# A change to a kernel

A Trainium2 kernel in raw Bass for eight cores. Each change is traced through the code before it is run; then its result is given, and at the end why.

## The inputs

From the reference program:

~~~python
D_MODEL = 1024
BATCH = 1
SEQ = 2048
DEPTH = 1
N_MIXERS = 2
ATTN_HEADS = 16
ATTN_KV_HEADS = 2
ATTN_HEAD_DIM = 64
WINDOW = 128
BLOCK = 128
ATTN_QKV_WIDTH = (ATTN_HEADS + 2 * ATTN_KV_HEADS) * ATTN_HEAD_DIM
MLSTM_HEADS = 8
MLSTM_QK_DIM = 64
MLSTM_V_DIM = 128
CHUNK = 64
MLSTM_IN_WIDTH = MLSTM_HEADS * (2 * MLSTM_QK_DIM + 2 * MLSTM_V_DIM) + 2 * MLSTM_HEADS
D_FF = 2816
CONV_WIDTH = 3
PLE_DIM = 256
LN_EPS = 1e-5
ALPHA = (2.0 * DEPTH) ** 0.25
BETA = (8.0 * DEPTH) ** -0.25
kernel_name = "hybrid_swa_sink_mlstm_convffn_deepnorm"
N_ATTN_LAYERS = _n_layers_of(0)
N_MLSTM_LAYERS = _n_layers_of(1)
_drawn_inputs = setup_inputs
def setup_inputs(seed: int = 0) -> dict:
    key = jax.random.key(seed)
    ks = jax.random.split(key, 24)
    nrm = lambda k, shape: jax.random.normal(k, shape, jnp.float32)
    NA, NM = N_ATTN_LAYERS, N_MLSTM_LAYERS
    f_bias = jnp.broadcast_to(jnp.linspace(3.0, 6.0, MLSTM_HEADS, dtype=jnp.float32), (NM, MLSTM_HEADS))
    mlstm_b_gates = jnp.concatenate(
        [0.1 * nrm(ks[8], (NM, MLSTM_HEADS)), f_bias + 0.1 * nrm(ks[9], (NM, MLSTM_HEADS))], axis=-1)
    return {
        "x": nrm(ks[0], (BATCH, SEQ, D_MODEL)),
        "p": nrm(ks[1], (DEPTH, BATCH, SEQ, PLE_DIM)),
        "attn_w_qkv": nrm(ks[2], (NA, D_MODEL, ATTN_QKV_WIDTH)) * D_MODEL ** -0.5,
        "attn_b_qkv": 0.02 * nrm(ks[3], (NA, ATTN_QKV_WIDTH)),
        "attn_sinks": 0.5 * nrm(ks[4], (NA, ATTN_HEADS)),
        "attn_w_o": nrm(ks[5], (NA, ATTN_HEADS * ATTN_HEAD_DIM, D_MODEL)) * (ATTN_HEADS * ATTN_HEAD_DIM) ** -0.5 * BETA,
        "mlstm_w_in": nrm(ks[6], (NM, D_MODEL, MLSTM_IN_WIDTH)) * D_MODEL ** -0.5,
        "mlstm_b_gates": mlstm_b_gates,
        "mlstm_w_out": nrm(ks[7], (NM, MLSTM_HEADS * MLSTM_V_DIM, D_MODEL)) * (MLSTM_HEADS * MLSTM_V_DIM) ** -0.5 * BETA,
        "ln1_g": 1.0 + 0.02 * nrm(ks[10], (DEPTH, D_MODEL)),
        "ln1_b": 0.02 * nrm(ks[11], (DEPTH, D_MODEL)),
        "ffn_w_up": nrm(ks[12], (DEPTH, D_MODEL, 2 * D_FF)) * D_MODEL ** -0.5,
        "ffn_conv_w": nrm(ks[13], (DEPTH, CONV_WIDTH, 2 * D_FF)) * CONV_WIDTH ** -0.5,
        "ffn_conv_b": 0.02 * nrm(ks[14], (DEPTH, 2 * D_FF)),
        "ffn_w_down": nrm(ks[15], (DEPTH, D_FF, D_MODEL)) * D_FF ** -0.5 * BETA,
        "ple_w": nrm(ks[16], (DEPTH, PLE_DIM, D_MODEL)) * PLE_DIM ** -0.5,
        "ple_gate_w": nrm(ks[17], (DEPTH, D_MODEL, D_MODEL)) * D_MODEL ** -0.5,
        "ple_gate_b": 0.02 * nrm(ks[18], (DEPTH, D_MODEL)),
        "ln2_g": 1.0 + 0.02 * nrm(ks[19], (DEPTH, D_MODEL)),
        "ln2_b": 0.02 * nrm(ks[20], (DEPTH, D_MODEL)),
    }
def setup_inputs(seed=0):
    import zlib
    import numpy as np
    out = dict(_drawn_inputs(seed))
    spreads = {}
    factors = {'attn_b_qkv': 5.879,
     'attn_sinks': 5.822,
     'ln1_g': 2.987,
     'ln1_b': 2.894,
     'ffn_conv_b': 6.984,
     'ple_gate_b': 64.0,
     'ln2_g': 8.07,
     'ln2_b': 8.379}
    for name, (base, spread) in spreads.items():
        noise = np.random.default_rng([zlib.crc32(name.encode()), seed]).standard_normal(out[name].shape)
        drawn = base * np.exp(spread * noise) if base else spread * noise
        out[name] = __import__('jax').numpy.asarray(drawn.astype(out[name].dtype))
    for name, factor in factors.items():
        out[name] = (out[name] * factor).astype(out[name].dtype)
    return out
~~~

## The kernel

This version passes the check below. Parts that the changes do not touch are left out, as marked.

~~~python
from contextlib import ExitStack
import numpy as np
import concourse.bass as bass
from concourse import mybir
F32 = mybir.dt.float32
F32R = mybir.dt.float32r
ALU = mybir.AluOpType
ACT = mybir.ActivationFunctionType
P = 128
CORES = 8
SEQ, D = 2048, 1024
HEADS, KV, HD = 16, 2, 64
PAIRS = HEADS // KV
FF, PLE = 2816, 256
WINDOW, CONV = 128, 3
KT = D // P
NF = FF // P
HALF = 512
TOK = SEQ // CORES
TB = TOK // P
HALO = CONV - 1
NQ = HALO + TOK
NK = WINDOW + NQ
HK = HALO + P
HR = HALO * PAIRS
ALPHA = 2.0 ** 0.25
EPS = 1e-5
# ... lines 28 to 36 stand in the diff
EARLY = KT // 2 + 1
# ... lines 38 to 44 stand in the diff
RESIDUAL = [(half, b, part) for half in range(2) for b in range(2) for part in range(3)]
C_CONV = 0
# ... lines 47 to 50 left out
C_BV = C_BK + 1
C_END = C_BV + 1
# ... lines 53 to 73 stand in the diff
               "uu": lambda i: w_up[2 * i + 1], "d": lambda i: w_down[i]}
    with ExitStack() as ctx:
# ... lines 76 to 85 left out
        def new(name, shape, dt=F32):
            return nc.alloc_sbuf_tensor_at(name, shape, dt, offset=room(size(shape)))
        def share(*tensors):
            place = room(max(sum(size(s) for _, s, _ in ts) for ts in tensors))
            made = []
            for ts in tensors:
                o = place
                for name, shape, dt in ts:
                    made.append(nc.alloc_sbuf_tensor_at(name, shape, dt, offset=o))
                    o += size(shape)
            return made
        raw = [new(f"raw{i}", [P, 1024]) for i in range(RAW)]
        split = [[new(f"w{i}{part}", [P, 1024], F32R) for part in ("h", "l")] for i in range(SPLIT)]
        x_raw = new("x_raw", [P, KT, NK])
        xh, xl, x1h, x1l = share([("xh", [P, KT, NK], F32R), ("xl", [P, KT, NK], F32R)],
                                 [("x1h", [P, KT, NQ], F32R), ("x1l", [P, KT, NQ], F32R)])
        qh, ql, g2_b, b2_b, gelu0, gelu1, acth0, acth1, acth2, acth3, actl0, actl1, actl2, actl3, tap0, tap1 = share(
            [("qh", [P, PAIRS, NQ], F32R), ("ql", [P, PAIRS, NQ], F32R)],
# ... lines 104 to 110 stand in the diff
        xs, x1s, qs, os_ = (xh, xl), (x1h, x1l), (qh, ql), (oh, ol)
        acts = ((acth0, actl0), (acth1, actl1), (acth2, actl2), (acth3, actl3))
# ... lines 113 to 120 left out
        g1_b, b1_b, gate_bb = new("g1_b", [P, D]), new("b1_b", [P, D]), new("gate_bb", [P, D])
        cols, table = new("cols", [P, C_END]), new("table", [P, T_END])
        hal = new("hal", [P, H_END])
        ident, ones = new("ident", [P, P]), new("ones", [P, P])
# ... lines 125 to 127 left out
        rden, rden_b = new("rden", [P, 2, TB, KV]), new("rden_b", [P, 2, TB, KV, HD])
        rdenT = new("rdenT", [P, TOK])
# ... lines 130 to 135 stand in the diff
        hz, hsq = new("hz", [P, KT, HALO]), new("hsq", [P, KT, HALO])
        mhalf = new("mhalf", [P, HALO])
        stats, mv = new("stats", [P, TB, KT, 6]), new("mv", [P, TB, 2])
        rstd, shift = new("rstd", [P, TB, 1]), new("shift", [P, TB, 1])
        bank = [ctx.enter_context(nc.psum_tensor(f"bank{i}", [P, HALF], F32)) for i in range(8)]
        def sem(name):
            return ctx.enter_context(nc.semaphore(name))
# ... lines 143 to 149 left out
        rows1_in, rows2_in = sem("rows1_in"), sem("rows2_in")
        w_hi, w_lo_gp, w_lo_ve, w_used = sem("w_hi"), sem("w_lo_gp"), sem("w_lo_ve"), sem("w_used")
# ... lines 152 to 155 left out
        q_sum, q_hi, q_lo = sem("q_sum"), sem("q_hi"), sem("q_lo")
        qk_ps, logits_ok, exps_ok, rden_ok = sem("qk_ps"), sem("logits_ok"), sem("exps_ok"), sem("rden_ok")
        esink_ok, prob_turned, probT_ok = sem("esink_ok"), sem("prob_turned"), [sem("probT_ok0"), sem("probT_ok1")]
        rden_spread, h_read = sem("rden_spread"), sem("h_read")
        pv_ps, rden_turned, rdenT_ok, o_ok, o_hi, o_lo = (sem("pv_ps"), sem("rden_turned"), sem("rdenT_ok"), sem("o_ok"),
                                                          sem("o_hi"), sem("o_lo"))
        hq_zero, hq_ok = sem("hq_zero"), sem("hq_ok")
# ... lines 163 to 170 stand in the diff
        hz_ps, hz_mean, hz_sq, hz_sum, hz_hi, hz_lo = (sem("hz_ps"), sem("hz_mean"), sem("hz_sq"), sem("hz_sum"), sem("hz_hi"),
                                                        sem("hz_lo"))
        gate_ps, gate_sum, gate_sig, resid, rows1_ok = (sem("gate_ps"), sem("gate_sum"), sem("gate_sig"), sem("resid"),
                                                        sem("rows1_ok"))
        resid_in = sem("resid_in")
        tapg_ok, tapu_ok, convg_ok, gelu_ok = sem("tapg_ok"), sem("tapu_ok"), sem("convg_ok"), sem("gelu_ok")
# ... lines 177 to 191 stand in the diff
            return bank[f % 2 * 2 + (kind == "uu")]
        def added_by(f):
            return sum(part > 0 for _, _, part in RESIDUAL[:max(0, f - SUMS_FROM + 1)])
# ... lines 195 to 200 stand in the diff
            return (w_lo_ve, lows_before(u + 1, True)) if low_on_vector(u) else (w_lo_gp, lows_before(u + 1, False))
        def blocks(w):
            return w[:, :].rearrange("p (k m) -> p k m", k=KT)
        def f32(ap):
            return ap.bitcast(F32)
        block = ctx.enter_context(nc.Block())
        @block.sync
        def _(sp):
            def load(u):
# ... lines 210 to 215 stand in the diff
            def load_early(u, first, end):
                kind, n = ORDER[u]
                s = slice(early_part(u, first).start, early_part(u, end - 1).stop)
                sp.dma_start(raw[u][:, s], weights[kind](n)[:, s]).then_inc(early_in[u][first], 16)
            def load_x(first, end):
                sp.dma_start(x_raw[:, first:end, :], xT[:, first:end, :]).then_inc(x_in[first], 16)
# ... lines 222 to 237 left out
            sp.dma_start(table[:, 0:T_QS], tables[:, 0:T_QS]).then_inc(table_in, 16)
            load(EARLY + 1)
            sp.dma_start(p_raw[:, :, :], pT_in[:, :, :]).then_inc(p_in, 16)
            load(EARLY + 2)
            sp.dma_start(cols[:, 0:C_G1], columns[:, 0:C_G1]).then_inc(conv_in, 16)
            for u in range(EARLY + 3, UNIT["o", 0]):
# ... lines 244 to 249 stand in the diff
            for row, to in ((ln2_g, g2_b), (ln2_b, b2_b)):
                sp.dma_start(to[:, :], row[0, :].partition_broadcast(P)).then_inc(rows2_in, 16)
            for u in range(UNIT["ug", 1], len(ORDER)):
                load(u)
            for i, (b, first, end) in enumerate(OUT_PARTS):
                sp.wait_ge(y_ve, i + 1)
                sp.dma_start(out[b, :, first:end], y[:, b, first:end]).then_inc(stored, 16)
            sp.wait_ge(stored, 16 * len(OUT_PARTS))
        @block.tensor
        def _(pe):
            def mm3(o, a, b, start, stop):
# ... lines 261 to 272 stand in the diff
            def first_units():
                outs = (bank[B_K][:, 0:NK], q_bank(0)[:, 0:NQ], bank[B_V][:, 0:NK])
# ... lines 275 to 286 left out
            def tokens(x, first, n):
                return [lambda k, i=i: x[i][:, k, first:first + n] for i in range(2)]
# ... lines 289 to 313 left out
            def turn_v():
                pe.wait_ge(v_sum, 1)
                pe.wait_ge(ident_ok, 1)
                for i in range(TB + 1):
                    pe.transpose(bank[B_VT][:, i * P:(i + 1) * P], v_tmp[:, HALO + i * P:HALO + (i + 1) * P], ident[:, :])
                pe.transpose(bank[B_VT][0:HALO, HALF - P:HALF], v_tmp[:, 0:HALO], ident[:, :]).then_inc(v_turned, 1)
# ... lines 320 to 325 stand in the diff
                        for h in range(KV):
                            last = pe.transpose(bank[B_PT[b]][:, (2 * kt + h) * P:(2 * kt + h + 1) * P],
                                                prob[:, b, h, kt * P:(kt + 1) * P], ident[:, :])
                    last.then_inc(prob_turned, 1)
            def weigh_v(j):
# ... lines 331 to 338 stand in the diff
                    slots = slice(1, 3) if t == 1 else slice(t * 3 // 2, t * 3 // 2 + 1)
                    for h in range(KV):
# ... lines 341 to 343 left out
            def turn_rden(j):
                pe.wait_ge(rden_spread, j + 1)
                for b in range(TB):
                    last = pe.transpose(bank[B_PV[j % 2]][:, TOK + b * P:TOK + (b + 1) * P],
                                        rden_b[:, j % 2, b].rearrange("p h d -> p (h d)"), ident[:, :])
# ... lines 349 to 355 stand in the diff
                                         hqs[a][h * HD:(h + 1) * HD, :],
                                         ks[e][h * HD:(h + 1) * HD, 0:HK],
                                         start=n == 0, stop=n == 2, skip_group_check=True)
                last.then_inc(h_qk, 1)
            def halo_turn_prob():
                pe.wait_ge(h_exp, 1)
                for h in range(KV):
                    pe.transpose(bank[B_H][:, h * HR:(h + 1) * HR], hprob[0:HR, h, HALO:HK], ident[0:HR, 0:HR])
                for h in range(KV):
                    last = pe.transpose(bank[B_H][0:HALO, (KV + h) * HR:(KV + h + 1) * HR], hprob[0:HR, h, 0:HALO],
                                        ident[0:HR, 0:HR])
                last.then_inc(h_turned, 1)
            def halo_weigh_v():
                pe.wait_ge(h_probT, 1)
                for h in range(KV):
                    s = slice(h * HD, (h + 1) * HD)
                    pe.matmul(bank[B_H][0:HR, TOK + h * HD:TOK + (h + 1) * HD], hprobT[:, h, :], v[:, 0, s], start=True, stop=False,
                              skip_group_check=True)
                    last = pe.matmul(bank[B_H][0:HR, TOK + h * HD:TOK + (h + 1) * HD], hprobT_first[0:HALO, h, :], v_first[0:HALO, s],
                                     start=False, stop=True, skip_group_check=True)
                last.then_inc(h_pv, 1)
            def halo_turn_o():
                pe.wait_ge(h_o, 1)
                pe.transpose(bank[B_H][:, 0:HR], ho[0:HR, :], ident[0:HR, 0:HR]).then_inc(h_oT, 1)
            def embed(i, b, k):
                u = UNIT["p", i]
# ... lines 382 to 389 stand in the diff
                if k == 1:
# ... lines 391 to 413 stand in the diff
            def turn_x1(k):
                if k == 1:
                    pe.wait_ge(ple_ok, 2 * TB - 1)
# ... lines 417 to 495 left out
            for j in range(PAIRS - 1):
# ... lines 497 to 504 left out
                        embed(0, 0, k)
                if j >= 1:
# ... lines 507 to 531 stand in the diff
            turn_x1(0)
            turn_x1(1)
            for k in range(KT):
                gates(k)
# ... lines 536 to 542 stand in the diff
                    halo_mean(hsq[:, :, :])
            pe.wait_ge(hz_lo, 1)
# ... lines 545 to 551 left out
        def _(sc):
            def copy(o, i):
                return sc.activation(o, i, ACT.Copy)
            def high(kind, i):
                u = UNIT[kind, i]
                sc.wait_ge(raw_in[u % RAW], 16 * (u // RAW + (u % RAW >= EARLY)))
                if u >= SPLIT:
                    sc.wait_ge(w_used, u - SPLIT + 1)
                copy(split[u % SPLIT][0][:, :], raw[u % RAW][:, :]).then_inc(w_hi, 1)
# ... lines 561 to 583 left out
            def halo_exps():
                sc.wait_ge(h_max, 1)
                for h in range(KV):
                    sc.activation(hprob[0:HR, h, :], hprob[0:HR, h, :], ACT.Exp, scale=hal[0:HR, H_SLOPE + h:H_SLOPE + h + 1],
                                  bias=hbias[0:HR, h:h + 1], accum_out=hden[0:HR, h:h + 1])
                sc.activation(hesink[0:HR, :], hsmx[0:HR, :], ACT.Exp).then_inc(h_exp, 1)
            def prob_out(j):
                sc.wait_ge(prob_turned, j * TB + 1)
                if j >= 1:
                    sc.wait_ge(pv_ps, j)
# ... lines 594 to 600 stand in the diff
                else:
                    sc.wait_ge(*used("p", i))
                copy(ple[:, b, i * HALF:(i + 1) * HALF], bank[B_PLE[i][b]][:, :]).then_inc(ple_ok, 1)
# ... lines 604 to 624 left out
            for j in range(PAIRS):
# ... lines 626 to 630 left out
                    o_high(j - 2)
                exps(j)
# ... lines 633 to 647 stand in the diff
                if j == PAIRS - 2:
# ... lines 649 to 680 stand in the diff
                    sc.wait_ge(hz_sum, 1)
                    copy(x1h[:, :, 0:HALO], hz[:, :, :]).then_inc(hz_hi, 1)
# ... lines 683 to 720 left out
        def _(ve):
            def own():
                ve.drain()
            def low(kind, i):
                u = UNIT[kind, i]
                w = split[u % SPLIT]
                ve.wait_ge(w_hi, u + 1 - EARLY)
                ve.tensor_tensor(w[1][:, :], raw[u % RAW][:, :], f32(w[0][:, :]), ALU.subtract).then_inc(w_lo_ve, 1)
# ... lines 729 to 742 left out
            def logits(j):
                ve.wait_ge(qk_ps, j + 1)
                if j >= 1:
                    ve.wait_ge(prob_turned, TB * j)
                for b in range(TB):
                    for h in range(KV):
                        last = ve.tensor_tensor_reduce(prob[:, b, h, :], bank[B_QK[h]][:, b * 2 * P:(b + 1) * 2 * P],
                                                       table[:, T_DIST + b * 2 * P:T_DIST + (b + 1) * 2 * P],
                                                       -SLOPES[h * PAIRS + j], nsink_b[:, h, j:j + 1],
                                                       ALU.add, ALU.min, negm[:, j % 2, b, h:h + 1])
                    last.then_inc(logits_ok, 1)
# ... lines 754 to 759 left out
            def prob_out(j):
                ve.wait_ge(prob_turned, j * TB + 2)
                if j >= 1:
                    ve.wait_ge(pv_ps, j)
                ve.tensor_copy(probT[:, 2:4].rearrange("p a h q -> p (a h q)"), bank[B_PT[1]][:, :]).then_inc(probT_ok[1], 1)
            def divide_o(j):
                pv = bank[B_PV[j % 2]]
                ve.wait_ge(rdenT_ok, j + 1)
# ... lines 768 to 774 stand in the diff
                ve.tensor_tensor(xl[:, k, :], x_raw[:, k, :], f32(xh[:, k, :]), ALU.subtract).then_inc(x_lo, 1)
# ... lines 776 to 793 left out
            for j in range(PAIRS):
                if j >= 2:
# ... lines 796 to 801 stand in the diff
                        last = ve.tensor_tensor_reduce(hprob[0:HR, h, :], bank[B_HS[h]][0:HR, 0:HK],
# ... lines 803 to 809 stand in the diff
                    low_o(j - 2)
# ... lines 811 to 818 left out
                if j == PAIRS - 1:
                    own()
                    ve.scalar_tensor_tensor(hbias[0:HR, :], hm[0:HR, :], -1.0, hal[0:HR, H_SLOPE:H_SLOPE + KV],
# ... lines 822 to 893 stand in the diff
                                 cols[:, C_B1 + k:C_B1 + k + 1], ALU.mult, ALU.add).then_inc(x1_sum, 1)
# ... lines 895 to 908 left out
            add_x1(0)
# ... lines 910 to 917 stand in the diff
                    add_x1(k + 2)
# ... lines 919 to 922 left out
            ve.tensor_tensor(x1l[:, :, 0:HALO], hz[:, :, :], f32(x1h[:, :, 0:HALO]), ALU.subtract).then_inc(hz_lo, 1)
# ... lines 924 to 951 left out
                old_taps("ug", 0, f, tapg_ok).then_inc(convg_ok, 1)
                old_taps("uu", 1, f, tapu_ok)
# ... lines 954 to 988 left out
        def _(gp):
# ... lines 990 to 995 stand in the diff
            gp.wait_ge(const_ok, 1)
            gp.affine_select(out=ident[:, :], in_=ident[:, :], compare_op=ALU.not_equal, fill=1.0, base=0,
                             pattern=[[-1, P]], channel_multiplier=1).then_inc(ident_ok, 1)
            def lows(first, end):
                for u in range(first, end):
                    if not low_on_vector(u):
                        w = split[u % SPLIT]
                        gp.wait_ge(w_hi, u + 1 - EARLY)
                        gp.tensor_tensor(w[1][:, :], raw[u % RAW][:, :], f32(w[0][:, :]), ALU.subtract).then_inc(w_lo_gp, 1)
# ... lines 1005 to 1009 left out
            def spread_rden(j):
                gp.wait_ge(rden_ok, j + 1)
                gp.tensor_copy(rden_b[:, j % 2], rden[:, j % 2].unsqueeze(3).to_broadcast([P, TB, KV, HD])).then_inc(rden_spread, 1)
            for j in range(PAIRS - 1):
                spread_rden(j)
                if j < PAIRS - 2:
                    lows(UNIT["q", 3] + j, UNIT["q", 4] + j)
# ... lines 1017 to 1028 stand in the diff
                return ap.unsqueeze(1).to_broadcast([P, KT, HALO])
            lows(UNIT["g", 3], UNIT["g", 5])
            gp.wait_ge(hz_mean, 1)
            gp.tensor_tensor(hz[:, :, :], x_raw[:, :, NK - NQ:NK - TOK], per_token(hmean[:, :]), ALU.subtract)
            gp.drain()
            gp.tensor_tensor(hsq[:, :, :], hz[:, :, :], hz[:, :, :], ALU.mult).then_inc(hz_sq, 1)
# ... lines 1035 to 1041 left out
            gp.drain()
            gp.tensor_tensor(hz[:, :, :], hz[:, :, :], per_block(cols[:, C_B1:C_B1 + KT]), ALU.add)
            gp.drain()
            gp.tensor_scalar(hz[:, :, :], hz[:, :, :], table[:, T_REAL:T_REAL + 1], None, ALU.mult).then_inc(hz_sum, 1)
# ... lines 1046 to 1052 stand in the diff
                gp.tensor_tensor(y[:, b, :], y[:, b, :], b1_b[:, :], ALU.add).then_inc(resid, 1)
                lows(UNIT["d", 2 * b + 1], UNIT["d", 2 * b + 2])
            lows(UNIT["d", 2 * TB], len(ORDER))
            for b in range(TB):
                gp.wait_ge(ln2_var, b + 1)
                inverse_deviation(rstd[:, b, :], mv[:, b, 1:2]).then_inc(ln2_rstd, 1)
def halo_and_tokens(a, core, before):
    first = core * TOK - before
# ... lines 1061 to 1064 left out
def shape_tables(core):
# ... lines 1066 to 1068 left out
    table = np.zeros((P, T_END), np.float32)
# ... lines 1070 to 1074 left out
    for j in range(PAIRS):
        for h in range(KV):
# ... lines 1077 to 1082 stand in the diff
        for j in range(PAIRS):
            for h in range(KV):
# ... lines 1085 to 1087 left out
def kernel(**inputs):
# ... lines 1089 to 1095 left out
    first = np.stack([wkv[0], wq[0], wkv[1]]).reshape(len(FIRST), P, KT // 2, 2, P).transpose(2, 1, 3, 0, 4)
# ... lines 1097 to 1099 left out
    columns = np.concatenate([
        conv.transpose(3, 2, 1, 0).reshape(P, -1), a["ln1_g"][0].reshape(KT, P).T, a["ln1_b"][0].reshape(KT, P).T,
# ... lines 1102 to 1108 stand in the diff
        "w_down": a["ffn_w_down"][0].reshape(NF, P, D),
        "columns": columns,
# ... lines 1111 to 1113 left out
    shared = {name: np.ascontiguousarray(value) for name, value in shared.items()}
    maps = []
    for core in range(CORES):
        table, halo = shape_tables(core)
# ... lines 1118 to 1126 stand in the diff
    build(nc, *args, result)
    done = run_bass_kernel_spmd(nc, maps, core_ids=list(range(CORES)))
    return np.concatenate([r["result"].reshape(TOK, D) for r in done.results], axis=0).reshape(1, SEQ, D)
~~~

## The check

Each version is built for the chip and then run in the instruction-level simulator with its race detector on. The run must end, and the outputs must be finite and agree with the reference within bounds. A version can fail by a data race, a semaphore race, a deadlock, NaN or inf, wrong values, a read of memory that it has not written, or a refusal by the build. The simulator fills memory that was never written with NaN and refuses most reads of bytes that still belong to an earlier tile. The race detector takes semaphore waits and drains, with what follows from them, as order. Queue order serves between TensorE's matmuls and transposes, except in the row-tile case below; on another engine it does not order a compute instruction's write after an earlier compute instruction's read, whatever the distance. It also counts as data races, when nothing orders them, two engines on one PSUM bank and 32-partition quadrant, reads included; two matmuls from different row tiles of one tiling mode into one bank and quadrant; and two Pool instructions in which different Q7 cores both read or both write the same 16 partitions, the cores being counted from each operand's start partition. A wait on an engine's compute instruction covers its earlier compute instructions. Most reads of SBUF or PSUM bytes last written under another tensor's name are refused, padding included.

## Change 1, to the kernel above

~~~diff
--- before.py
+++ after.py
@@ -28,9 +28,10 @@
 MASKED = -1e30
 SLOPES = [2.0 ** (-8.0 * (h + 1) / HEADS) for h in range(HEADS)]
 LATE = 4
+O_FIRST = 4
 FIRST = ("k", "q0", "v")
 ORDER = ([("e", t) for t in range(KT // 2)] + [("q", j) for j in range(1, PAIRS)] + [("p", 0)]
-         + [("o", n) for n in range(KT)] + [("p", 1)] + [("g", k) for k in range(KT)] + [("ug", 0), ("uu", 0)]
+         + [("o", j) for j in range(PAIRS)] + [("p", 1)] + [("g", k) for k in range(KT)] + [("ug", 0), ("uu", 0)]
          + [u for f in range(1, NF - LATE + 1) for u in (("ug", f), ("uu", f), ("d", f - 1))]
          + [u for f in range(NF - LATE + 1, NF) for u in (("ug", f), ("uu", f))] + [("d", f) for f in range(NF - LATE, NF)])
 UNIT = {name: u for u, name in enumerate(ORDER)}
@@ -38,7 +39,7 @@
 X_PARTS = [(0, 1), (1, 2), (2, 4), (4, 6), (6, 7), (7, 8)]
 RAW = 6
 SPLIT = 6
-WARM_START, WARM_LN1 = 16, 5
+WARM_START, WARM_LN1 = 16, 2
 ACTS = LATE
 SUMS_FROM = 6
 OUT_PARTS = [(0, 0, HALF), (0, HALF, D), (1, 0, HALF), (1, HALF, HALF + HALF // 2), (1, HALF + HALF // 2, D)]
@@ -53,21 +54,21 @@
 T_DIST = 0
 T_QS = T_DIST + TB * 2 * P
 T_REAL = T_QS + PAIRS
-T_END = T_REAL + 1
+T_SEL = T_REAL + 1
+T_END = T_SEL + 2 * HALO
 H_DIST = 0
 H_SLOPE = H_DIST + HK
 H_INV = H_SLOPE + KV
 H_SINK = H_INV + KV
 H_END = H_SINK + KV
-Z_PARTS = [(0, 4), (4, 6), (6, 7), (7, 8)]
-ZN_PARTS = [(0, 1), (1, 4), (4, 7), (7, 8)]
+ZN_PARTS = [(0, 1), (1, 4), (4, 8)]
 ZN_FIRST = [n for n, _ in ZN_PARTS]
 def low_on_vector(u):
     kind, i = ORDER[u]
-    return (kind == "d" and 1 <= i < NF - LATE) or (kind in ("o", "g") and i % 2 == 1) or (kind, i) == ("ug", 0)
+    return (kind == "d" and 1 <= i < NF - LATE) or (kind in ("o", "g") and i % 2 == 1 and (kind, i) != ("g", 1)) or (kind, i) == ("ug", 0)
 def lows_before(u, vector):
     return sum(low_on_vector(i) == vector for i in range(EARLY, u))
-def build(nc, xT, pT_in, w_first, w_q, w_o, w_ple, w_gate, w_up, w_down, columns, tables, halo_tables, sinks,
+def build(nc, xT, pT_in, w_first, w_q, w_o, w_ple, w_gate, w_up, w_down, x_rows, columns, tables, halo_tables, sinks,
           ln1_g, ln1_b, gate_b, ln2_g, ln2_b, out):
     weights = {"e": lambda i: w_first[i], "q": lambda i: w_q[i - 1], "p": lambda i: w_ple[i],
                "o": lambda i: w_o[i], "g": lambda i: w_gate[i], "ug": lambda i: w_up[2 * i],
@@ -104,7 +105,7 @@
             [("g2_b", [P, D], F32), ("b2_b", [P, D], F32)] + [(f"gelu{i}", [P, TOK], F32) for i in range(2)]
             + [(f"act{part}{i}", [P, TOK], F32R) for part in "hl" for i in range(ACTS)]
             + [(f"tap{i}", [P, TOK], F32) for i in range(2)])
-        oh, ol, zn, gate = share([("oh", [P, PAIRS, NQ], F32R), ("ol", [P, PAIRS, NQ], F32R)],
+        oh, ol, zn, gate = share([("oh", [P, PAIRS, TOK], F32R), ("ol", [P, PAIRS, TOK], F32R)],
                                  [("zn", [P, TB, D], F32), ("gate", [P, TB, D], F32)])
         prob, probT, y = share([("prob", [P, TB, KV, 2 * P], F32), ("probT", [P, 2 * TB, KV, P], F32)],
                                [("y", [P, TB, D], F32)])
@@ -130,6 +131,9 @@
         hprob, hprobT, hprobT_first = new("hprob", [P, KV, HK]), new("hprobT", [P, KV, HR]), new("hprobT_first", [P, KV, HR])
         hqs = [new(f"hq{part}", [P, P], F32R) for part in ("h", "l")]
         ho = new("ho", [P, KV * HD])
+        hoT = new("hoT", [P, PAIRS, 32])
+        hsum = new("hsum", [P, HALF])
+        x_tok = new("x_tok", [P, TB, D])
         hsink, hm, hbias, hsmx, hesink, hden, hrden = (
             new(n, [P, KV]) for n in ("hsink", "hm", "hbias", "hsmx", "hesink", "hden", "hrden"))
         hmean, hvar = new("hmean", [P, HALO]), new("hvar", [P, HALO])
@@ -163,8 +167,9 @@
         h_qk, h_max, h_exp, h_turned, h_probT = sem("h_qk"), sem("h_max"), sem("h_exp"), sem("h_turned"), sem("h_probT")
         h_pv, h_o, h_oT, h_hi, h_lo = sem("h_pv"), sem("h_o"), sem("h_oT"), sem("h_hi"), sem("h_lo")
         ple_ps, ple_ok = sem("ple_ps"), sem("ple_ok")
-        z_ok, z_turned, z_read, ln1_ok, zn_ve, zn_act = sem("z_ok"), sem("z_turned"), sem("z_read"), sem("ln1_ok"), sem("zn_ve"), \
-            sem("zn_act")
+        o_ps, ln1_ok, zn_ve, zn_act, x_tok_in = sem("o_ps"), sem("ln1_ok"), sem("zn_ve"), sem("zn_act"), sem("x_tok_in")
+        halo_used = sem("halo_used")
+        hsum_ok, hz_turned, hz_ok = sem("hsum_ok"), sem("hz_turned"), sem("hz_ok")
         x1_turned, x1_sum, x1_hi, x1_lo = sem("x1_turned"), sem("x1_sum"), sem("x1_hi"), sem("x1_lo")
         ln1_var, ln1_rstd, ln2_var, ln2_rstd, hz_var, hz_rstd = (sem("ln1_var"), sem("ln1_rstd"), sem("ln2_var"),
                                                                  sem("ln2_rstd"), sem("hz_var"), sem("hz_rstd"))
@@ -177,15 +182,15 @@
         prod_ok, act_hi, act_lo, down_ps = sem("prod_ok"), sem("act_hi"), sem("act_lo"), sem("down_ps")
         y_ve, stored = sem("y_ve"), sem("stored")
         B_Q, B_QK, B_PT, B_PV, B_V, B_VT = (0, 1), (2, 3), (4, 5), (6, 7), 6, 7
-        B_K, B_H, B_HS = B_PT[0], 0, (0, 6)
-        B_O, B_X1, B_PLE, B_HALO = (0, 1), (1, 2), ((1, 1), (2, 3)), 3
+        B_K, B_H, B_HS = B_PT[0], 0, (0, B_PT[1])
+        B_WARM, B_X1, B_PLE, B_HALO = 1, (1, 2), ((1, 1), (2, 0)), 3
         def rows_bank(b, half):
             return 4 + 2 * half + b
         def z_rows(b, n, end=None):
             end = end or n + 1
-            if n == KT - 1:
-                return bank[B_O[0]][:, b * P:(b + 1) * P]
             return bank[rows_bank(b, n // 4)][:, n % 4 * P:(n % 4 + end - n) * P]
+        def halo_sums():
+            return bank[B_HALO][:, HALF // 2:HALF // 2 + KT * HALO].rearrange("p (k t) -> p k t", k=KT)
         def q_bank(j):
             return bank[B_Q[(j + 1) % 2]]
         def up_bank(kind, f):
@@ -195,6 +200,8 @@
         def early_part(u, i):
             width = len(FIRST) * P if ORDER[u][0] == "e" else HALF
             return slice(i * width, (i + 1) * width)
+        def raw_of(u):
+            return raw[u % RAW]
         def used(kind, i):
             return w_used, UNIT[kind, i] + 1
         def low_done(u):
@@ -210,6 +217,8 @@
                 kind, i = ORDER[u]
                 if RAW <= u < RAW + EARLY:
                     sp.wait_ge(early_lo, 2 * (u - RAW + 1))
+                elif u >= RAW and ORDER[u - RAW][0] == "o":
+                    sp.wait_ge(halo_used, 1 + ORDER[u - RAW][1] // O_FIRST)
                 elif u >= RAW:
                     sp.wait_ge(*low_done(u - RAW))
                 sp.dma_start(raw[u % RAW][:, :], weights[kind](i)).then_inc(raw_in[u % RAW], 16)
@@ -244,6 +253,8 @@
                 load(u)
             for row, to in ((ln1_g, g1_b), (ln1_b, b1_b), (gate_b, gate_bb)):
                 sp.dma_start(to[:, :], row[0, :].partition_broadcast(P)).then_inc(rows1_in, 16)
+            for b in range(TB):
+                sp.dma_start(x_tok[:, b, :], x_rows[b]).then_inc(x_tok_in, 16)
             for u in range(UNIT["o", 0], UNIT["ug", 1]):
                 load(u)
             sp.wait_ge(*used("o", 0))
@@ -261,12 +272,10 @@
                 pe.matmul(o, a[0], b[0], start=start, stop=False, skip_group_check=True)
                 pe.matmul(o, a[0], b[1], start=False, stop=False, skip_group_check=True)
                 return pe.matmul(o, a[1], b[0], start=False, stop=stop, skip_group_check=True)
-            def stationary(u, o, x, x_ready=None):
+            def stationary(u, o, x):
                 pe.wait_ge(*low_done(u))
                 w = split[u % SPLIT]
                 for k in range(KT):
-                    if x_ready == o_lo and k == PAIRS - 1:
-                        pe.wait_ge(o_lo, PAIRS)
                     last = mm3(o, [blocks(w[i])[:, k, :] for i in range(2)], [x[i](k) for i in range(2)],
                                k == 0, k == KT - 1)
                 last.then_inc(w_used, 1)
@@ -320,6 +329,8 @@
             def turn_prob(j):
                 for b in range(TB):
                     pe.wait_ge(exps_ok, j * TB + b + 1)
+                    if (j, b) == (PAIRS - 1, 1):
+                        pe.wait_ge(h_read, 1)
                     if j >= 1:
                         pe.wait_ge(probT_ok[b], j)
                     for kt in range(2):
@@ -331,8 +342,6 @@
                 pe.wait_ge(v_ok, 1)
                 if j >= 2:
                     pe.wait_ge(o_lo, j - 1)
-                if j == PAIRS - 2:
-                    pe.wait_ge(h_read, 1)
                 for b in range(TB):
                     pe.wait_ge(probT_ok[b], j + 1)
                 for t, first, end in ((1, 0, TOK), (0, 0, P), (2, P, TOK)):
@@ -349,7 +358,8 @@
                 last.then_inc(rden_turned, 1)
             def halo_scores():
                 pe.wait_ge(hq_ok, 1)
-                pe.wait_ge(o_lo, PAIRS - 3)
+                pe.wait_ge(q_lo, PAIRS)
+                pe.wait_ge(probT_ok[1], PAIRS - 1)
                 for n, (a, e) in enumerate(((0, 0), (0, 1), (1, 0))):
                     for h in range(KV):
                         last = pe.matmul(bank[B_HS[h]][:, 0:HK],
@@ -382,8 +392,8 @@
                 if (b, k) == (0, 0):
                     pe.wait_ge(*low_done(u))
                     pe.wait_ge(p_lo, 1)
-                if k == 0 and (i, b) != (0, 0):
-                    pe.wait_ge(ple_ok, 1 if i == 0 else 2)
+                if (i, b, k) == (0, 1, 0):
+                    pe.wait_ge(ple_ok, 1)
                 w = split[u % SPLIT]
                 last = mm3(bank[B_PLE[i][b]][:, :], [ps_[e][:, k, b * P:(b + 1) * P] for e in range(2)],
                            [w[e][:, k * HALF:(k + 1) * HALF] for e in range(2)], k == 0, k == 1)
@@ -391,23 +401,33 @@
                     last.then_inc(w_used if b == TB - 1 else ple_ps, 1)
             def keep_warm(n):
                 for _ in range(n):
-                    pe.matmul(bank[B_O[1]][:, 0:P], ones[:, :], ones[:, :], start=True, stop=True, skip_group_check=True)
-            def project_o(n):
-                if n == 0:
-                    pe.wait_ge(h_lo, 1)
-                    pe.wait_ge(o_lo, PAIRS - 1)
-                if n == 1:
-                    pe.wait_ge(ple_ok, TB)
-                if n >= 2:
-                    pe.wait_ge(z_ok, n - 1)
-                stationary(UNIT["o", n], bank[B_O[n % 2]][:, 0:NQ], tokens(os_, 0, NQ), o_lo)
-            def turn_z(n):
-                pe.wait_ge(z_ok, n + 1)
-                if n == Z_PARTS[1][1]:
-                    pe.wait_ge(z_read, 2)
-                for b in range(TB):
-                    last = pe.transpose(z_rows(b, n), x_raw[:, n, NK - TOK + b * P:NK - TOK + (b + 1) * P], ident[:, :])
-                last.then_inc(z_turned, 1)
+                    pe.matmul(bank[B_WARM][:, 0:P], ones[:, :], ones[:, :], start=True, stop=True, skip_group_check=True)
+            def project_o(j, b, half, last_use):
+                u = UNIT["o", j]
+                pe.wait_ge(*low_done(u))
+                pe.wait_ge(o_lo, PAIRS if half or j >= O_FIRST else j + 1)
+                w = split[u % SPLIT]
+                last = mm3(bank[rows_bank(b, half)][:, :], [os_[i][:, j, b * P:(b + 1) * P] for i in range(2)],
+                           [w[i][:, half * HALF:(half + 1) * HALF] for i in range(2)], j == 0, j == PAIRS - 1)
+                if last_use:
+                    last.then_inc(w_used, 1)
+                return last
+            def project_halo(first, end):
+                pe.wait_ge(h_lo, 1)
+                for j in range(first, end):
+                    w = raw_of(UNIT["o", j])
+                    for half in range(2):
+                        g = (j % 2 * 2 + half) * 32
+                        last = pe.matmul(bank[B_HALO][g:g + 32, :], hoT[:, j, :], w[:, half * HALF:(half + 1) * HALF],
+                                         start=j < 2, stop=j >= PAIRS - 2, skip_group_check=True)
+                last.then_inc(halo_used, 1)
+            def turn_halo():
+                pe.wait_ge(hsum_ok, 1)
+                for k in range(KT):
+                    sel = T_SEL + k // 4 * HALO
+                    last = pe.matmul(halo_sums()[:, k, :], hsum[:, k % 4 * P:(k % 4 + 1) * P], table[:, sel:sel + HALO],
+                                     start=True, stop=True, skip_group_check=True)
+                last.then_inc(hz_turned, 1)
             def wait_normalised(part):
                 pe.wait_ge(zn_ve, part + 1)
                 pe.wait_ge(zn_act, part + 1)
@@ -507,25 +527,39 @@
                     weigh_v(j - 1)
                     turn_rden(j - 1)
                 turn_prob(j)
+            scores(PAIRS - 1)
             halo_scores()
-            scores(PAIRS - 1)
             embed(0, 1, 0)
             weigh_v(PAIRS - 2)
             turn_rden(PAIRS - 2)
             turn_prob(PAIRS - 1)
-            halo_turn_prob()
             embed(0, 1, 1)
-            halo_weigh_v()
             weigh_v(PAIRS - 1)
-            halo_turn_o()
-            turn_rden(PAIRS - 1)
-            for n in range(KT):
-                project_o(n)
-                if n >= 1:
-                    turn_z(n - 1)
+            for j in range(O_FIRST):
+                for b in range(TB):
+                    project_o(j, b, 0, False)
+                if j == 0:
+                    halo_turn_prob()
+                    turn_rden(PAIRS - 1)
+                elif j == 1:
+                    halo_weigh_v()
+                elif j == 2:
+                    halo_turn_o()
+            project_halo(0, O_FIRST)
+            for j in range(O_FIRST):
+                for b in range(TB):
+                    project_o(j, b, 1, b == TB - 1)
+            for b in range(TB):
+                for half in range(2):
+                    if (b, half) == (TB - 1, 1):
+                        project_halo(O_FIRST, PAIRS)
+                    for j in range(O_FIRST, PAIRS):
+                        last = project_o(j, b, half, (b, half) == (TB - 1, 1))
+                    if (b, half) != (TB - 1, 1):
+                        last.then_inc(o_ps, 1)
             embed(1, 0, 0)
-            turn_z(KT - 1)
             embed(1, 0, 1)
+            turn_halo()
             for k in range(2):
                 embed(1, 1, k)
             keep_warm(WARM_LN1)
@@ -536,7 +570,7 @@
                 if k + 2 < KT:
                     turn_x1(k + 2)
                 if k == 0:
-                    pe.wait_ge(ple_ok, 2 * TB)
+                    pe.wait_ge(hz_ok, 1)
                     halo_mean(x_raw[:, :, NK - NQ:NK - TOK])
                 if k == 2:
                     pe.wait_ge(hz_sq, 1)
@@ -594,7 +628,7 @@
                 copy(probT[:, 0:2].rearrange("p a h q -> p (a h q)"), bank[B_PT[0]][:, :]).then_inc(probT_ok[0], 1)
             def o_high(j):
                 sc.wait_ge(o_ok, j + 1)
-                copy(oh[:, j, HALO:NQ], bank[B_PV[j % 2]][:, 0:TOK]).then_inc(o_hi, 1)
+                copy(oh[:, j, :], bank[B_PV[j % 2]][:, 0:TOK]).then_inc(o_hi, 1)
             def ple_out(i, b):
                 if b == 0:
                     sc.wait_ge(ple_ps, i + 1)
@@ -633,15 +667,17 @@
                 if j + 1 < PAIRS:
                     q_high(j + 1)
                 else:
+                    prob_out(PAIRS - 1)
                     halo_exps()
-                    prob_out(PAIRS - 1)
                 exp_sink(j)
                 if j + 3 < PAIRS:
                     high("q", j + 3)
                 elif j + 3 == PAIRS:
                     high("p", 0)
-                else:
-                    high("o", j + 2 - PAIRS)
+                elif j == PAIRS - 2:
+                    high("o", 0)
+                if j == PAIRS - 2:
+                    high("o", 1)
                 if j == 1:
                     sc.wait_ge(p_in, 16)
                     copy(ps_[0][:, :, :], p_raw[:, :, :]).then_inc(p_hi, 1)
@@ -649,32 +685,36 @@
                     ple_out(0, 0)
             rden_out(PAIRS - 2)
             o_high(PAIRS - 2)
-            sc.wait_ge(h_oT, 1)
-            copy(oh[:, :, 0:HALO], bank[B_H][:, 0:HR].rearrange("p (t j) -> p j t", t=HALO)).then_inc(h_hi, 1)
+            for n in range(2, 3):
+                high("o", n)
             rden_out(PAIRS - 1)
             o_high(PAIRS - 1)
             ple_out(0, 1)
-            for n in range(2, KT):
+            high("o", 3)
+            sc.wait_ge(h_oT, 1)
+            copy(hoT[:, :, 0:HALO], bank[B_H][:, 0:HR].rearrange("p (t j) -> p j t", t=HALO)).then_inc(h_lo, 1)
+            for n in range(4, PAIRS):
                 high("o", n)
             high("p", 1)
-            for k in range(3):
-                high("g", k)
-            ple_out(1, 0)
+            high("g", 0)
+            sc.wait_ge(*used("o", PAIRS - 1))
             sc.wait_ge(ln1_ok, 1)
             def normalise_z(part):
                 n, end = ZN_PARTS[part]
-                if part == len(ZN_PARTS) - 1:
-                    sc.wait_ge(zn_ve, part + 1)
-                sc.activation(zn[:, 1, n * P:end * P], z_rows(1, n, end), ACT.Identity, scale=rstd[:, 1, :],
-                              bias=shift[:, 1, :]).then_inc(zn_act, 1)
-            normalise_z(0)
-            normalise_z(1)
+                sc.activation(zn[:, 0, n * P:end * P], z_rows(0, n, end), ACT.Identity, scale=rstd[:, 0, :],
+                              bias=shift[:, 0, :]).then_inc(zn_act, 1)
+            for part in range(2):
+                normalise_z(part)
+            sc.wait_ge(halo_used, 2)
+            copy(hsum[:, :], bank[B_HALO][:, :]).then_inc(hsum_ok, 1)
+            high("g", 1)
+            ple_out(1, 0)
+            normalise_z(2)
             ple_out(1, 1)
+            high("g", 2)
             for k in range(KT):
                 sc.wait_ge(x1_sum, k + 1)
                 copy(x1h[:, k, HALO:NQ], bank[B_X1[k % 2]][:, 0:TOK]).then_inc(x1_hi, 1)
-                if k in (0, 1):
-                    normalise_z(k + 2)
                 if k + 3 < KT:
                     high("g", k + 3)
                 if k == KT - 2:
@@ -768,7 +808,7 @@
                 ve.tensor_tensor(pv[:, 0:TOK], pv[:, 0:TOK], rdenT[:, :], ALU.mult).then_inc(o_ok, 1)
             def low_o(j):
                 ve.wait_ge(o_hi, j + 1)
-                ve.tensor_tensor(ol[:, j, HALO:NQ], bank[B_PV[j % 2]][:, 0:TOK], f32(oh[:, j, HALO:NQ]),
+                ve.tensor_tensor(ol[:, j, :], bank[B_PV[j % 2]][:, 0:TOK], f32(oh[:, j, :]),
                                  ALU.subtract).then_inc(o_lo, 1)
             for k in range(KT):
                 ve.wait_ge(x_hi, k + 1)
@@ -796,6 +836,7 @@
                     divide_o(j - 2)
                 if j >= 1:
                     prob_out(j - 1)
+                logits(j)
                 if j == PAIRS - 1:
                     ve.wait_ge(h_qk, 1)
                     for h in range(KV):
@@ -803,7 +844,6 @@
                                                        hal[0:HR, H_DIST:H_DIST + HK], 1.0, hsink[0:HR, h:h + 1],
                                                        ALU.add, ALU.max, hm[0:HR, h:h + 1])
                     last.then_inc(h_read, 1)
-                logits(j)
                 if j + 1 < PAIRS:
                     add_q(j + 1)
                 if j >= 2:
@@ -822,72 +862,66 @@
                                             ALU.mult, ALU.mult)
                     own()
                     ve.tensor_tensor(hsmx[0:HR, :], hal[0:HR, H_SINK:H_SINK + KV], hbias[0:HR, :], ALU.add).then_inc(h_max, 1)
-                    ve.wait_ge(h_turned, 1)
-                    ve.tensor_copy(hprobT[:, :, :].rearrange("p h r -> p (h r)"), bank[B_H][:, 0:KV * HR])
-                    ve.tensor_copy(hprobT_first[0:HALO, :, :].rearrange("p h r -> p (h r)"),
-                                   bank[B_H][0:HALO, KV * HR:2 * KV * HR]).then_inc(h_probT, 1)
+                    low("o", 1)
                     prob_out(PAIRS - 1)
                 inverse(j)
+            divide_o(PAIRS - 2)
+            low_o(PAIRS - 2)
             ve.wait_ge(h_exp, 1)
             ve.tensor_tensor(hden[0:HR, :], hden[0:HR, :], hesink[0:HR, :], ALU.add)
             own()
             ve.reciprocal(hrden[0:HR, :], hden[0:HR, :])
-            own()
+            ve.wait_ge(h_turned, 1)
+            ve.tensor_copy(hprobT[:, :, :].rearrange("p h r -> p (h r)"), bank[B_H][:, 0:KV * HR])
+            ve.tensor_copy(hprobT_first[0:HALO, :, :].rearrange("p h r -> p (h r)"),
+                           bank[B_H][0:HALO, KV * HR:2 * KV * HR]).then_inc(h_probT, 1)
+            divide_o(PAIRS - 1)
+            low_o(PAIRS - 1)
+            low("o", 3)
             ve.wait_ge(h_pv, 1)
             ve.tensor_tensor(ho[0:HR, :].rearrange("r (h d) -> r h d", h=KV),
                              bank[B_H][0:HR, TOK:TOK + KV * HD].rearrange("r (h d) -> r h d", h=KV),
                              hrden[0:HR, :].unsqueeze(2).to_broadcast([HR, KV, HD]), ALU.mult).then_inc(h_o, 1)
-            divide_o(PAIRS - 2)
-            low_o(PAIRS - 2)
-            ve.wait_ge(h_hi, 1)
-            ve.tensor_tensor(ol[:, :, 0:HALO], bank[B_H][:, 0:HR].rearrange("p (t j) -> p j t", t=HALO),
-                             f32(oh[:, :, 0:HALO]), ALU.subtract).then_inc(h_lo, 1)
-            divide_o(PAIRS - 1)
-            low_o(PAIRS - 1)
-            low("o", 1)
             def ln_stats(b, part, src):
                 return ve.bn_stats(stats[:, b, part, :], src)
-            def ln1_stats(first, end):
-                for b in range(TB):
-                    for n in range(first, end):
-                        last = ln_stats(b, n, z_rows(b, n))
-                return last
             def ln_var(b, parts):
                 return ve.bn_aggr(mv[:, b, :], stats[:, b, 0:parts, :])
             def ln_shift(b):
                 return ve.scalar_tensor_tensor(shift[:, b, :], mv[:, b, 0:1], -1.0, rstd[:, b, :], ALU.mult, ALU.mult)
-            for n in range(KT):
-                if n in (KT - 2, KT - 1):
-                    first, end = Z_PARTS[n - KT + 2]
-                    ve.wait_ge(z_turned, end)
-                    ln1_stats(first, end).then_inc(z_read, 1)
-                ve.wait_ge(*used("o", n))
-                ve.scalar_tensor_tensor(x_raw[:, n, NK - NQ:NK], x_raw[:, n, NK - NQ:NK], ALPHA, bank[B_O[n % 2]][:, 0:NQ],
-                                        ALU.mult, ALU.add).then_inc(z_ok, 1)
-                if n % 2 == 0 and n + 3 < KT:
-                    low("o", n + 3)
-                if n == 1:
-                    ve.wait_ge(rows1_in, 16 * 3)
-                    ve.tensor_scalar(g1_b[:, :], g1_b[:, :], ALPHA, None, ALU.mult)
-                    ve.tensor_scalar(b1_b[:, :], b1_b[:, :], ALPHA, None, ALU.mult).then_inc(rows1_ok, 1)
-                if n == 5:
-                    low("g", 1)
-            for n, end in Z_PARTS[2:]:
-                ve.wait_ge(z_turned, end)
-                ln1_stats(n, end)
-            own()
+            low("o", 5)
+            ve.wait_ge(rows1_in, 16 * 3)
+            ve.tensor_scalar(g1_b[:, :], g1_b[:, :], ALPHA, None, ALU.mult)
+            ve.tensor_scalar(b1_b[:, :], b1_b[:, :], ALPHA, None, ALU.mult).then_inc(rows1_ok, 1)
+            low("o", 7)
+            ve.wait_ge(x_tok_in, 16 * TB)
             for b in range(TB):
-                ln_var(b, KT)
-            own()
-            ve.tensor_scalar(rstd[:, :, 0], mv[:, :, 1], EPS, None, ALU.add).then_inc(ln1_var, 1)
-            ve.wait_ge(ln1_rstd, 1)
-            ln_shift(1).then_inc(ln1_ok, 1)
+                for half in range(2):
+                    if (b, half) == (TB - 1, 1):
+                        ve.wait_ge(*used("o", PAIRS - 1))
+                    else:
+                        ve.wait_ge(o_ps, 2 * b + half + 1)
+                    z = bank[rows_bank(b, half)][:, :]
+                    ve.scalar_tensor_tensor(z, x_tok[:, b, half * HALF:(half + 1) * HALF], ALPHA, z, ALU.mult, ALU.add)
+                    own()
+                    ln_stats(b, half, z)
+                own()
+                ln_var(b, 2)
+                own()
+                ve.tensor_scalar(rstd[:, b, :], mv[:, b, 1:2], EPS, None, ALU.add).then_inc(ln1_var, 1)
+                if b == 0:
+                    ve.wait_ge(ln1_rstd, 1)
+                    ln_shift(0).then_inc(ln1_ok, 1)
+            ve.wait_ge(ln1_rstd, 2)
             def normalise_z(part):
                 n, end = ZN_PARTS[part]
-                ve.tensor_scalar(zn[:, 0, n * P:end * P], z_rows(0, n, end), mv[:, 0, 0:1], rstd[:, 0, :],
+                ve.tensor_scalar(zn[:, 1, n * P:end * P], z_rows(1, n, end), mv[:, 1, 0:1], rstd[:, 1, :],
                                  ALU.subtract, ALU.mult).then_inc(zn_ve, 1)
             normalise_z(0)
             normalise_z(1)
+            def halo_z():
+                halo = x_raw[:, :, NK - NQ:NK - TOK]
+                ve.wait_ge(hz_turned, 1)
+                ve.scalar_tensor_tensor(halo, halo, ALPHA, halo_sums(), ALU.mult, ALU.add).then_inc(hz_ok, 1)
             def add_x1(k):
                 ve.wait_ge(x1_turned, k + 1)
                 ve.tensor_scalar(bank[B_X1[k % 2]][:, 0:TOK], bank[B_X1[k % 2]][:, 0:TOK], cols[:, C_G1 + k:C_G1 + k + 1],
@@ -910,8 +944,8 @@
             add_x1(1)
             low_x1(0)
             normalise_z(2)
-            normalise_z(3)
             low_x1(1)
+            halo_z()
             for k in range(KT):
                 halo_ln1(k)
                 if k + 2 < KT:
@@ -990,6 +1024,7 @@
             gp.memset(ones[:, :], 1.0 / D).then_inc(ones_ok, 1)
             gp.memset(ident[:, :], 0.0).then_inc(const_ok, 1)
             gp.memset(mhalf[:, :], -0.5)
+            gp.memset(hoT[:, :, :], 0.0)
             for i in range(2):
                 last = gp.memset(f32(hqs[i][:, :]), 0.0)
             last.then_inc(hq_zero, 1)
@@ -1017,12 +1052,13 @@
                 if j == 1:
                     gp.wait_ge(p_hi, 1)
                     gp.tensor_tensor(ps_[1][:, :, :], p_raw[:, :, :], f32(ps_[0][:, :, :]), ALU.subtract).then_inc(p_lo, 1)
-            gp.wait_ge(h_max, 1)
             lows(UNIT["o", 0], UNIT["o", 1])
             spread_rden(PAIRS - 1)
-            lows(UNIT["o", 1], UNIT["g", 3])
-            gp.wait_ge(ln1_var, 1)
-            gp.tensor_tensor(rstd[:, :, 0], rstd[:, :, 0], mhalf[:, 0:TB], ALU.pow).then_inc(ln1_rstd, 1)
+            lows(UNIT["o", 1], UNIT["g", 1])
+            for b in range(TB):
+                gp.wait_ge(ln1_var, b + 1)
+                gp.tensor_tensor(rstd[:, b, :], rstd[:, b, :], mhalf[:, 0:1], ALU.pow).then_inc(ln1_rstd, 1)
+            lows(UNIT["g", 1], UNIT["g", 3])
             def per_block(ap):
                 return ap.unsqueeze(2).to_broadcast([P, KT, HALO])
             def per_token(ap):
@@ -1046,7 +1082,7 @@
             gp.wait_ge(rows1_ok, 1)
             lows(UNIT["ug", 0], UNIT["d", 0])
             for b in range(TB):
-                gp.wait_ge(zn_act if b else zn_ve, len(ZN_PARTS))
+                gp.wait_ge(zn_ve if b else zn_act, len(ZN_PARTS))
                 gp.tensor_tensor(y[:, b, :], zn[:, b, :], g1_b[:, :], ALU.mult)
                 lows(UNIT["d", 2 * b], UNIT["d", 2 * b + 1])
                 gp.drain()
@@ -1077,6 +1113,9 @@
             table[h * HD:(h + 1) * HD, T_QS + j] = HD ** -0.5 / SLOPES[h * PAIRS + j]
     table[:, T_REAL] = core > 0
     halo = np.zeros((HR, H_END - KV), np.float32)
+    for group in range(4):
+        for t in range(HALO):
+            table[32 * group + t, T_SEL + group % 2 * HALO + t] = 1.0
     for t in range(HALO):
         d = P + t - np.arange(HK)
         halo[t * PAIRS:(t + 1) * PAIRS, H_DIST:H_DIST + HK] = np.where((d >= 0) & (d < WINDOW), -d, MASKED)
@@ -1102,7 +1141,7 @@
         bq.transpose(0, 2, 1).reshape(P, PAIRS), bkv.T], axis=1)
     shared = {
         "w_first": first.reshape(KT // 2, P, -1), "w_q": wq[1:],
-        "w_o": a["attn_w_o"][0].reshape(KV, PAIRS, HD, KT, P).transpose(3, 0, 2, 1, 4).reshape(KT, P, D),
+        "w_o": a["attn_w_o"][0].reshape(KV, PAIRS, HD, D).transpose(1, 0, 2, 3).reshape(PAIRS, P, D),
         "w_ple": a["ple_w"][0].reshape(2, P, 2, HALF).transpose(2, 1, 0, 3).reshape(2, P, D),
         "w_gate": a["ple_gate_w"][0].reshape(KT, P, D),
         "w_up": a["ffn_w_up"][0].reshape(KT, P, 2, NF, P).transpose(3, 2, 1, 0, 4).reshape(2 * NF, P, D),
@@ -1118,9 +1157,9 @@
         sinks = np.concatenate([heads.T] * HALO, axis=0)
         maps.append({
             "xT": feature_blocks(halo_and_tokens(x, core, NK - TOK)), "pT": feature_blocks(halo_and_tokens(p, core, 0)),
-            "tables": table, "halo_tables": np.ascontiguousarray(np.concatenate([halo, sinks], axis=1)), **shared})
+            "x_rows": np.ascontiguousarray(x[core * TOK:(core + 1) * TOK].reshape(TB, P, D)), "tables": table, "halo_tables": np.ascontiguousarray(np.concatenate([halo, sinks], axis=1)), **shared})
     nc = bacc.Bacc("TRN2", target_bir_lowering=False, num_devices=1)
-    names = ["xT", "pT", "w_first", "w_q", "w_o", "w_ple", "w_gate", "w_up", "w_down", "columns", "tables", "halo_tables", "sinks",
+    names = ["xT", "pT", "w_first", "w_q", "w_o", "w_ple", "w_gate", "w_up", "w_down", "x_rows", "columns", "tables", "halo_tables", "sinks",
              "ln1_g", "ln1_b", "gate_b", "ln2_g", "ln2_b"]
     args = [nc.dram_tensor(n, maps[0][n].shape, F32, kind="ExternalInput").ap() for n in names]
     result = nc.dram_tensor("result", (TB, P, D), F32, kind="ExternalOutput").ap()
~~~

### Trace

**Step 1. The diff, in order.**
- ORDER: `("o", j)` now names a head pair. Units: e 0-3, q 4-10, p0 11, o0-o7 12-19, p1 20, g0-g7 21-28, ug0 29. WARM_LN1 is 2.
- `T_SEL` adds 4 columns. `ZN_PARTS` has 3 parts. g1's low moves to Pool. `x_rows` is a new input.
- `oh`/`ol` shrink to TOK. New: `hoT`, `hsum`, `x_tok`, semaphores `o_ps`, `halo_used`, `hsum_ok`, `hz_turned`, `hz_ok`, `x_tok_in`.
- Banks: B_HS (0, 5), B_PLE (1,1),(2,0), B_WARM 1, z rows in 4-7.
- SP: raw reuse after an o unit waits `halo_used`; two `x_tok` DMAs.
- PE: `project_o`, `project_halo`, `turn_halo`; new order around the last pair.
- ACT, VE, Pool: reordered highs, lows, layer norm and halo work. Host: `w_o` layout, selectors, `x_rows`.

**Step 2. Raw reuse.** Load u=18 (o6, slot 0) replaces o0 and waits `halo_used` 1; 19, 20, 21 also wait 1; 22 to 25 replace o4 to o7 and wait 2. Does dropping `low_done(u - RAW)` let the DMA overwrite a high or low still reading? `project_halo(0, 4)` follows `project_o` of j 0..3, each with `pe.wait_ge(*low_done(u))`, and a low waits `w_hi`. The second call follows units 4..7 of (0,0). Both reads are covered by the PE's increment.

**Step 3. Split slots and counts.** ACT order is o0, o1 (j=6), o2, o3, o4..o7, p1, g0, g1, g2, g3: still unit order, so `w_hi` counts hold. High o6 waits `w_used` 13, raised by `project_o(0, 1, 1, True)`; o7 waits 14; p1 15; g0 16; g1 17. The PE raises 13..16 in the second half sweep and 17..20 in (1,1). Units 4..7 need highs requiring at most 14, already reached. VE lows are o1, o3, o5, o7; Pool lows o0, o2, o4, o6, p1, g0, then g1, g2, then g4. Both match `lows_before`. The later odd g lows stand in left-out lines.

**Step 4. Halo scores.** h=1 now writes bank 5. Bank 5's last reader is VE `prob_out(6)`, covered by `pe.wait_ge(probT_ok[1], PAIRS - 1)`; bank 0 held q7, covered by `q_lo` 8. The b=1 turn of pair 7 writes bank 5 after `h_read`. VE issues logits(7), waits `h_qk`, reads and signals; the PE issues scores(7), then halo_scores, before needing `h_read`. No cycle. The two row tiles use separate banks, so no row-tile conflict arises.

**Step 5. Tail of attention, as a deadlock question.** PE: turn_prob(7), weigh_v(7), project_o(0), halo_turn_prob, turn_rden(7), project_o(1), halo_weigh_v, project_o(2), halo_turn_o, project_o(3). VE: low o1, prob_out(7), inverse(7), divide/low 6, h_exp, h_turned copies, divide/low 7, low o3, h_pv. ACT: prob_out(7), halo_exps, o2, rden 7, o_high 7, ple_out(0,1), o3, h_oT, then o4. project_o(0) needs only Pool's o0 low and `o_lo` 1. project_o(2) needs Pool's o2, after spread_rden(7), fed by inverse(7). Every wait points backwards.

**Step 6. A removed drain.** `hrden` is written by reciprocal, and the `own()` after it is gone. Is the read in `ho` ordered? VE then increments `h_probT` on a later copy, the PE waits it before `h_pv`, and VE waits `h_pv` before the read. That round trip covers the reciprocal.

**Step 7. project_o banks.** Half 0 uses 4 and 5; weigh_v(7) had waited both `probT_ok` at 8, so their readers are done. Half 1 uses 6 and 7 and waits `o_lo` 8, after low_o(6), low_o(7) and the rden copy. Start is j == 0 and stop j == 7, one group per bank, so interleaving does not clear another group's bits. `o_ps` goes 1, 2, 3 and the fourth is `used("o", 7)`; VE waits the same.

**Step 8. Bank 3 halo group.** g = (j%2*2+half)*32 gives quadrants 0..3. j=0 starts 0 and 32, j=1 starts 64 and 96. The Trainium skill's PSUM page says a first matmul clears bits per bank and quadrant, so the four groups are independent. M is 32 and `hoT` columns 2..31 are zeroed by Pool; ordering to ACT and PE follows through later Pool signals such as o0's low. All 128 rows of `hsum` are therefore written.
turn_halo: for k=5, sel = T_SEL+2 and columns 128:256; ones at rows 32+t and 96+t pick groups 1 and 3, both half 1. Correct sum. It overwrites bank 3 after `hsum_ok`; halo_mean writes it after `hz_ok`. The load that covers T_SEL is in left-out lines.

**Step 9. PLE and warm banks.** Bank 1 is overwritten by keep_warm with no direct `ple_ok` 2 wait. ACT issues ple_out(0,1) before high o4, whose `w_hi` leads to the low that the PE waits; covered. Bank 2 (embed 1,0) was last read by logits(7), behind `exps_ok` 16. Bank 0 (embed 1,1) was last read by the `hoT` copy, behind `h_lo`. Bank 0's next writer, ug0, waits a low that follows ACT's ple_out(1,1). turn_x1(1) on bank 2 waits `ple_ok` 3.

**Step 10. Layer norm.** The stt has one PSUM input and fp32 output in the same PSUM tile, then `own()`, bn_stats over 512, `own()`, aggregate of 2, `own()`, rstd. Pool raises each to -0.5 separately, `ln1_rstd` 1 and 2. ACT reads banks 4 and 6 for b=0 while VE works in 5 and 7. `zn` lies over `oh`; ACT waits `used("o", 7)` and VE did too. Pool's choice `zn_ve if b else zn_act` matches the swap. Gates into banks 6 and 7 need part 2; that wait is in left-out lines.

**Step 11. The layer-norm junction.** ACT waits `ln1_ok`, then `halo_used` 2, then raw of g1, ple_out(1,0), part 2, ple_out(1,1). PE's turn_halo waits `hsum_ok`, before embed(1,1); ACT's used("p", 1) comes later. Pool waits `ln1_var` 2 after lows through g0 and p1, so embed(1,0) is not held by it. PE waits `hz_ok` after turn_x1(2); VE's halo_z follows low_x1(1), and turn_x1(1) was already issued. No cycle.

**Step 12. Values and space.** `w_o` becomes [pair, h*64+d, D], matching `oh` partitions. `x_rows` holds this core's own tokens, scaled by ALPHA once; x_raw's halo is scaled once too. Names and build arguments agree. Growth is x_tok 8192, hsum 2048, hoT 1024 and table 16 bytes, less 128 from the shared room. The total cannot be formed because several allocations are left out, so a refusal for space remains open.

**Step 13. Weighing.** No printed line gives a fault. The riskiest new access is the reuse of bank 3 and the raw slots by the halo projection, closed by `halo_used`, `hsum_ok` and `hz_ok`. The remaining doubts are SBUF space and left-out uses of the removed names or parts. The forecast is a pass.

Verdict before the run: it passes the check (chance of passing: 75 in 100).

### Result

The version passed the check. It also gave the right result on a Trainium2 chip.

## Why change 1 passed

A near version failed with a data race:

~~~text
PsumBankConflict: PSUM bank conflict (core 0): PE WRITE(bank3) and the earlier PE WRITE(bank3) both use PSUM bank 3, partitions 0-31, and nothing orders them: the earlier instruction is PE instruction #630 and engine PE is only synchronized with PE instructions through #623. PSUM collision: two Tensor Engine matmuls from different row tiles (stationary operands at SBUF partitions 0 and 64, tiling mode 32x128) write the same PSUM bank quadrant (partitions 0-127 and 0-127) without ordering. The PE array runs different row tiles of one tiling mode concurrently; on trn2 this is NRT error 1004 (PSUM_COLLISION) at 4 or more fp32 columns per matmul and silently wrong sums at 1-2 columns.
[cut]
~~~

From that version to this one:

~~~diff
--- before.py
+++ after.py
@@ -56,5 +56,5 @@
 T_REAL = T_QS + PAIRS
 T_SEL = T_REAL + 1
-T_END = T_SEL + HALO
+T_END = T_SEL + 2 * HALO
 H_DIST = 0
 H_SLOPE = H_DIST + HK
@@ -132,5 +132,5 @@
         hqs = [new(f"hq{part}", [P, P], F32R) for part in ("h", "l")]
         ho = new("ho", [P, KV * HD])
-        hoT = new("hoT", [P, PAIRS, HALO])
+        hoT = new("hoT", [P, PAIRS, 32])
         hsum = new("hsum", [P, HALF])
         x_tok = new("x_tok", [P, TB, D])
@@ -419,5 +419,5 @@
                     for half in range(2):
                         g = (j % 2 * 2 + half) * 32
-                        last = pe.matmul(bank[B_HALO][g:g + HALO, :], hoT[:, j, :], w[:, half * HALF:(half + 1) * HALF],
+                        last = pe.matmul(bank[B_HALO][g:g + 32, :], hoT[:, j, :], w[:, half * HALF:(half + 1) * HALF],
                                          start=j < 2, stop=j >= PAIRS - 2, skip_group_check=True)
                 last.then_inc(halo_used, 1)
@@ -425,8 +425,7 @@
                 pe.wait_ge(hsum_ok, 1)
                 for k in range(KT):
-                    for i in range(2):
-                        g = (2 * i + k // 4) * 32
-                        last = pe.matmul(halo_sums()[:, k, :], hsum[g:g + HALO, k % 4 * P:(k % 4 + 1) * P],
-                                         table[g:g + HALO, T_SEL:T_SEL + HALO], start=i == 0, stop=i == 1, skip_group_check=True)
+                    sel = T_SEL + k // 4 * HALO
+                    last = pe.matmul(halo_sums()[:, k, :], hsum[:, k % 4 * P:(k % 4 + 1) * P], table[:, sel:sel + HALO],
+                                     start=True, stop=True, skip_group_check=True)
                 last.then_inc(hz_turned, 1)
             def wait_normalised(part):
@@ -694,5 +693,5 @@
             high("o", 3)
             sc.wait_ge(h_oT, 1)
-            copy(hoT[:, :, :], bank[B_H][:, 0:HR].rearrange("p (t j) -> p j t", t=HALO)).then_inc(h_lo, 1)
+            copy(hoT[:, :, 0:HALO], bank[B_H][:, 0:HR].rearrange("p (t j) -> p j t", t=HALO)).then_inc(h_lo, 1)
             for n in range(4, PAIRS):
                 high("o", n)
@@ -1026,4 +1025,5 @@
             gp.memset(ident[:, :], 0.0).then_inc(const_ok, 1)
             gp.memset(mhalf[:, :], -0.5)
+            gp.memset(hoT[:, :, :], 0.0)
             for i in range(2):
                 last = gp.memset(f32(hqs[i][:, :]), 0.0)
@@ -1114,6 +1114,7 @@
     table[:, T_REAL] = core > 0
     halo = np.zeros((HR, H_END - KV), np.float32)
-    for row in range(P):
-        table[row, T_SEL + row % HALO] = 1.0
+    for group in range(4):
+        for t in range(HALO):
+            table[32 * group + t, T_SEL + group % 2 * HALO + t] = 1.0
     for t in range(HALO):
         d = P + t - np.arange(HK)
~~~

The easiest place to break was `turn_halo`, which adds the even-pair and odd-pair halo sums held in different quadrants of `hsum`. This version does it in one matmul per block: `hsum[:, k % 4 * P:(k % 4 + 1) * P]` against `table[:, sel:sel + HALO]`, `start=True, stop=True`. All 128 rows contract together, so every matmul of `turn_halo` uses the same full-height row tile when it writes bank 3.

The near version used two matmuls, on `hsum[g:g + HALO, ...]` with `g = (2 * i + k // 4) * 32`. For `k` below 4 they start at partitions 0 and 64, and both write `halo_sums()[:, k, :]` with no wait between. The message names bank 3, stationary partitions 0 and 64 and mode 32x128, which fits this pair. It gives #630 and no id for the second instruction, so the exact block is only likely.

The deciding rule is in the message and the Trainium skill's PSUM page: different row tiles of one tiling mode may not write one bank and quadrant unordered.

The full contraction needs every `hsum` row finite. `hoT` is widened to 32 columns, `gp.memset(hoT[:, :, :], 0.0)` clears them, and `bank[B_HALO][g:g + 32, :]` fills each quadrant. The selector is one only at `32 * group + t`, in the columns of `group % 2`, which is the half.

The trace in hindsight. The forecast was right. Step 8 came nearest the decisive place. It showed that all 128 rows of `hsum` are written, and that for k=5 the selector picks rows 32+t and 96+t. Both recount correctly. It did not ask which row tiles `turn_halo` uses; step 4 asked that only for the halo scores. The safety of one full-height matmul was therefore left unargued.



Step 8's load of `T_SEL`, step 10's wait before the gates and step 12's total space rested on left-out lines. The pass settles the space doubt for the build, and shows no fault on the other two in these runs.

To carry over. When partial sums parked in different PSUM quadrants are copied to SBUF and added by matmul, check that all matmuls of one tiling mode into one PSUM bank and quadrant, even into different columns, use the same row tile or are ordered by a wait or an explicit drain. If they are merged into one full-height contraction, check that every unused row is written and selected by zero.
